# A change to a kernel

A Trainium2 kernel in Tile. Each change is traced through the code before it is run; then its result is given, and at the end why.

## The inputs

From the reference program:

~~~python
D_MODEL = 1024
BATCH = 1
SEQ = 512
DEPTH = 1
DEC_BATCH = 8
DEC_SEQ = 1
PAST_LEN = 4096
PAGE_SIZE = 128
MIX_WIDTH = D_MODEL
N_HEADS = 8
QK_NOPE = 64
QK_ROPE = 32
V_DIM = 64
MLA_WIDTH = N_HEADS * V_DIM
Q_RANK = D_MODEL // 4
KV_RANK = D_MODEL // 8
CHUNK = 128
N_CG = 8
CG_WIDTH = MIX_WIDTH - MLA_WIDTH
CG_DIM = CG_WIDTH // N_CG
D_FF = 2816
CONV_W = 3
PLE_DIM = 256
ROPE_THETA = 10000.0
EPS = 1e-6
Q_BLOCK = 128
SCALE = (QK_NOPE + QK_ROPE) ** -0.5
OFF_KV = Q_RANK
OFF_KR = Q_RANK + KV_RANK
OFF_U = OFF_KR + QK_ROPE
OFF_V = OFF_U + CG_WIDTH
IN_WIDTH = OFF_V + CG_WIDTH
kernel_name = 'hybrid_mla_chunkmlp_convffn_ple_step'
~~~

The reference program's inputs, by name, type and shape:

~~~text
x_prompt: float32 [1, 512, 1024]
x_sample: float32 [8, 1, 1024]
cache_ckv: float32 [1, 320, 128, 128]
cache_krope: float32 [1, 320, 128, 32]
state_conv: float32 [1, 8, 2, 5632]
page_table: int32 [8, 32]
p_prompt: float32 [1, 1, 512, 256]
p_sample: float32 [1, 8, 1, 256]
attn_norm_w: float32 [1, 1024]
w_in: float32 [1, 1024, 1440]
q_norm_w: float32 [1, 256]
w_uq: float32 [1, 256, 768]
q_nope_norm_w: float32 [1, 64]
q_rope_norm_w: float32 [1, 32]
kv_norm_w: float32 [1, 128]
k_rope_norm_w: float32 [1, 32]
w_uk: float32 [1, 128, 8, 64]
k_nope_norm_w: float32 [1, 64]
w_uv: float32 [1, 128, 8, 64]
w_s: float32 [1, 8, 128, 128]
b_s: float32 [1, 8, 128]
w_o: float32 [1, 1024, 1024]
ffn_norm_w: float32 [1, 1024]
w_ff_in: float32 [1, 1024, 5632]
conv_w: float32 [1, 3, 5632]
conv_b: float32 [1, 5632]
w_ff_out: float32 [1, 2816, 1024]
ple_norm_w: float32 [1, 1024]
w_ple_gate: float32 [1, 1024, 1024]
w_ple_proj: float32 [1, 256, 1024]
ple_post_norm_w: float32 [1, 1024]
~~~

## The kernel

This version passes the check below. Parts that the changes do not touch are left out, as marked.

~~~python
from contextlib import ExitStack
import concourse.bass as bass
import concourse.tile as tile
from concourse import mybir
from concourse._compat import with_exitstack
F32 = mybir.dt.float32
F32R = mybir.dt.float32r
BF16 = mybir.dt.bfloat16
I32 = mybir.dt.int32
U32 = mybir.dt.uint32
AF = mybir.ActivationFunctionType
ALU = mybir.AluOpType
AX = mybir.AxisListType
PSUM = bass.MemoryType.PSUM
D = 1024
T = 512
B = 8
NT = T + B
HT = NT // 2
DN = 64
DR = 32
DQ = DN + DR
R = 128
NPG = 32
NPOOL = 320
PAGE = 128
CGW = 512
NFF = 22
SCALE = float(DQ) ** -0.5
EPS = 1e-6
NCONST = 1389
NEG = -1.0e30
NU = 20
NW = 9
NWR = 3
NG = 10
NAT = 8
KRQ = 2
EF = 3
PF = 2
@with_exitstack
def trunk_step(ctx: ExitStack, tc: tile.TileContext, I, O):
    nc = tc.nc
    cp = ctx.enter_context(tc.tile_pool(name="cp", bufs=1))
    up = ctx.enter_context(tc.tile_pool(name="up", bufs=1))
    pmm = ctx.enter_context(tc.tile_pool(name="pmm", bufs=3, space=PSUM))
    pms = ctx.enter_context(tc.tile_pool(name="pms", bufs=2, space=PSUM))
    uid = [0]
    def nm(s):
        uid[0] += 1
        return f"{s}_{uid[0]}"
    def U(dt=F32):
        return up.tile([128, 1040], dt, tag="U", name=nm("u"), bufs=NU)
    def W(dt=F32):
        return up.tile([128, 1024], dt, tag="W", name=nm("w"), bufs=NW)
    def WR(dt=F32):
        return up.tile([128, 1024], dt, tag="WR", name=nm("wr"), bufs=NWR)
    def G(dt=F32):
        return up.tile([128, 520], dt, tag="G", name=nm("g"), bufs=NG)
    def A(dt=F32):
        return up.tile([128, 520], dt, tag="A", name=nm("a"), bufs=NAT)
    def Q(dt=F32):
        return up.tile([128, 512], dt, tag="sq", name=nm("sq"), bufs=3)
    def S(w=16, dt=F32):
        return up.tile([128, w], dt, tag=f"s{w}", name=nm("s"), bufs=10 if w == 16 else 1)
    def const(shape, dt, name):
        return cp.tile(shape, dt, tag=name, name=name)
    def mm():
        return pmm.tile([128, 2, 512], F32, tag="mm", name=nm("mm"))
    def ms():
        return pms.tile([128, 512], F32, tag="ms", name=nm("ms"))
    def u3(t, a, b):
        return t[:, 0:a * b].rearrange("p (a b) -> p a b", a=a)
    def pair(n, dt=F32):
        return [u3(U(dt), 2, NT) for _ in range(n)]
    g_at = const([128, 8], F32, "g_at")
    nc.sync.dma_start(g_at, I["g_at"])
    cst = const([128, NCONST], F32, "cst")
    off = [0]
    def take(n):
        off[0] += n
        return cst[:, off[0] - n:off[0]]
    g_ff, g_pl, g_po, g_q = take(8), take(8), take(8), take(2)
    g_kv, g_kr, g_qr = take(128), take(32), take(32)
    pid = take(1)
    g_qn, g_kn = take(1), take(1)
    rope_t = take(320).rearrange("p (t f) -> p t f", t=5)
    ident = take(128)
    trilT = take(128)
    maskf = take(128)
    cw = take(176).rearrange("p (m k) -> p m k", k=4)
    row8 = take(272)
    sel = take(8)
    sel_last = take(8)
    gqk8 = row8[:8, 0:128].rearrange("p (a d) -> p a d", a=2)
    ws8 = row8[:8, 128:144].rearrange("p (a d) -> p a d", a=2)
    eye8 = row8[:8, 144:272].rearrange("p (a d) -> p a d", a=2)
    ones = const([128, 128], F32, "ones")
    nc.vector.memset(ones, 1.0)
    inv_n = const([128, 3], F32, "inv_n")
    for i, n in enumerate((256, 128, 32)):
        nc.vector.memset(inv_n[:, i:i + 1], 1.0 / n)
    def sub(dl, src, dh, eng="v"):
        return (nc.vector if eng == "v" else nc.gpsimd).tensor_sub(dl, src, dh.bitcast(F32))
    def split(dh, dl, src, scale=None, h="a", l="v"):
        if h == "a":
            if scale is None:
                nc.scalar.copy(dh, src)
            else:
                nc.scalar.activation(dh, src, AF.Copy, scale=scale)
        else:
            nc.vector.tensor_copy(dh, src)
        if scale is None:
            sub(dl, src, dh, l)
        else:
            nc.vector.scalar_tensor_tensor(dl, src, scale, dh.bitcast(F32), op0=ALU.mult, op1=ALU.subtract)
    def mm3(out, lh, ll, rh, rl, start, stop):
        nc.tensor.matmul(out, lh, rh, start=start, stop=False)
        nc.tensor.matmul(out, lh, rl, start=False, stop=False)
        return nc.tensor.matmul(out, ll, rh, start=False, stop=stop)
    def mm_cols(out, lhsT, rhs):
        for q in range(0, 128, 32):
            r = nc.tensor.matmul(out[q:q + 32], lhsT[:, q:q + 32], rhs, start=True, stop=True, tile_position=(0, q))
        return r
    def newton(out, var, y0, t):
        nc.vector.scalar_tensor_tensor(t, var, -0.5, t, op0=ALU.mult, op1=ALU.mult)
        nc.vector.scalar_tensor_tensor(out, t, 1.5, y0, op0=ALU.add, op1=ALU.mult)
    def rsqrt_big(out, var, y0, t):
        nc.scalar.activation(y0, var, AF.Ln)
        nc.scalar.activation(y0, y0, AF.Exp, scale=-0.5)
        nc.scalar.activation(t, y0, AF.Square)
        newton(out, var, y0, t)
    def rsqrt_small(out, var, y, t):
        nc.vector.tensor_scalar(y.bitcast(I32), var.bitcast(I32), 1, None, op0=ALU.arith_shift_right)
        nc.vector.tensor_scalar(y.bitcast(I32), y.bitcast(I32), -1.0, float(0x5F3759DF), op0=ALU.mult, op1=ALU.add)
        for i in range(3):
            nc.vector.tensor_mul(t, y, y)
            newton(out if i == 2 else y, var, y, t)
    wunits = []
    wraw = []
    wsrc = {}
    wtiles = []
    def wq_add(src, w, l="v", scale=None, tile_=W, parts=1):
        cuts = [(i * w // parts, (i + 1) * w // parts) for i in range(parts)]
        wunits.append((src, l, scale or [None] * parts, tile_, cuts))
        return len(wunits) - 1
    def wload(i):
        while len(wraw) <= i:
            src, _, _, _, cuts = wunits[len(wraw)]
            wraw.append(WR())
            for a, b in cuts if len(wraw) == 1 else [(0, cuts[-1][1])]:
                nc.sync.dma_start(wraw[-1][:, a:b], src[:, a:b])
    def wget(i, ahead=3):
        while len(wtiles) < min(i + 1 + ahead, len(wunits)):
            n = len(wtiles)
            wload(n)
            _, l, scale, tile_, cuts = wunits[n]
            wh, wl = tile_(F32R), tile_(F32R)
            for (a, b), sc in zip(cuts, scale):
                split(wh[:, a:b], wl[:, a:b], wraw[n][:, a:b], scale=sc, l=l)
            wsrc[n], wraw[n] = wraw[n], None
            wtiles.append((wh, wl))
        return wtiles[i]
    k_qkr = [wq_add(I["w_qkr"][j], 832, tile_=U, parts=1 if j else 2) for j in range(4)]
    k_uq = [wq_add(I["w_uq"][j], 768, scale=[g_q[:, i:i + 1] for i in range(2)], parts=2) for j in range(2)]
    k_u = [wq_add(I["w_u"][m], 1024) for m in range(4)]
    k_v = [wq_add(I["w_v"][j], 1024) for j in range(4)]
    class Norm:
        def __init__(self):
            self.acc = None
        def add(self, src):
            q = G()
            nc.scalar.activation(q, src, AF.Square)
            if self.acc is None:
                self.acc = q
            else:
                nc.vector.tensor_add(self.acc, self.acc, q)
        def finish(self, out):
            var, y0, t = G(), G(), G()
            for b in range(2):
                bs = slice(b * HT, (b + 1) * HT)
                ps = ms()
                nc.tensor.matmul(ps[:, 0:HT], ones, self.acc[:, bs], start=True, stop=True)
                nc.vector.tensor_scalar(var[:, bs], ps[:, 0:HT], 1.0 / D, EPS, op0=ALU.mult, op1=ALU.add)
            rsqrt_big(out, var, y0, t)
    nc.scalar.preload_act_table_set("natural_log_exp_and_others")
    TOK = [(0, 128), (128, 128), (256, 128), (384, 128), (512, 8)]
    ORD = (4, 0, 1, 2, 3)
    ps = ms()
    for i in range(7):
        nc.tensor.matmul(ps[:, 0:128], ones, ones, start=True, stop=True)
    xh, xl = [], []
    zps = [mm() for _ in range(2)]
    n0 = Norm()
    wz = []
    rstd_b = const([128, NT], F32, "rstd_b")
    rtok = const([128, 5], F32, "rtok")
    nc.gpsimd.memset(rtok, 1.0)
    xs = up.tile([128, 256], F32, tag="ss", name="xs", bufs=2).rearrange("p (k t) -> p k t", k=8)
    ps4 = mm()
    def z_mm(t, j):
        if t == 4:
            for i in range(2):
                k = 2 * j + i
                q = 32 * (k % 4)
                nc.tensor.matmul(ps4[q:q + 32, 0, 0:416], xs[:, k], u3(wsrc[k_qkr[j]], 2, 416)[:, i], start=k < 4, stop=k >= 4,
                                 tile_position=(0, q))
            return
        t0, n = TOK[t]
        sl = slice(t0, t0 + n)
        wh, wl = wz[j]
        for i in range(2):
            mm3(zps[t // 2][:n, t % 2, 0:416], xh[j][:, i, sl], xl[j][:, i, sl], u3(wh, 2, 416)[:, i], u3(wl, 2, 416)[:, i],
                j == 0 and i == 0, j == 3 and i == 1)
    xr = []
    for j in range(4):
        xr.append([A(), A()])
        for i in range(2):
            nc.sync.dma_start(xr[j][i], I["xT"][j][:, i])
            if i == (j > 0):
                wload(k_qkr[j])
        if j == 1:
            nc.sync.dma_start(cst, I["cst"])
    for j in range(4):
        h_, v = pair(2, F32R)
        for i in range(2):
            g = g_at[:, 2 * j + i:2 * j + i + 1]
            nc.scalar.activation(h_[:, i], xr[j][i], AF.Copy, scale=g)
            nc.gpsimd.tensor_scalar(xs[:, 2 * j + i], xr[j][i][:, NT - 32:NT], g, None, op0=ALU.mult)
            nc.vector.scalar_tensor_tensor(v[:, i], xr[j][i], g, h_[:, i].bitcast(F32), op0=ALU.mult, op1=ALU.subtract)
        xh.append(h_)
        xl.append(v)
        wz.append(wget(k_qkr[j], 0))
        for i in range(2):
            n0.add(xr[j][i])
        xr[j] = None
        if j < 2:
            for t in ORD:
                z_mm(t, j)
    uT = [None] * 4
    def u_mm(m):
        wh, wl = wget(k_u[m], 1)
        wh, wl = u3(wh, 8, 128), u3(wl, 8, 128)
        ps = mm()
        for kt in range(8):
            j, i = kt // 2, kt % 2
            for b in range(2):
                bs = slice(b * HT, (b + 1) * HT)
                mm3(ps[:, b, 0:HT], wh[:, kt], wl[:, kt], xh[j][:, i, bs], xl[j][:, i, bs], kt == 0, kt == 7)
        uT[m] = A()
        nc.vector.tensor_mul(u3(uT[m], 2, HT), ps[:, :, 0:HT], u3(rstd_b, 2, HT))
        nc.scalar.activation(uT[m], uT[m], AF.Gelu_apprx_tanh)
    sqs = [S(), S()]
    for ssq in sqs:
        nc.gpsimd.memset(ssq, 1.0)
    zr, qlat = {}, {}
    def z_out(t):
        n = TOK[t][1]
        ssq = sqs[t in (2, 3)]
        zr[t] = G()
        if t == 4:
            nc.gpsimd.memset(zr[4][:, 0:416], 1.0)
        z = zps[t // 2][:n, t % 2, 0:416] if t < 4 else ps4[:8, 1, 0:416]
        if t == 4:
            part = Q()
            nc.scalar.copy(part[:, 0:416], ps4[:, 0, 0:416])
            nc.tensor.matmul(z, sel_last, part[:, 0:416], start=True, stop=True)
        nc.scalar.copy(zr[t][:n, 0:416], z)
        junk = Q()
        for i, (a, b) in enumerate(((0, 256), (256, 384), (384, 416))):
            k = t * 3 + i
            nc.scalar.activation(junk[:n, a:b], z[:, a:b], AF.Square, accum_out=ssq[:n, k:k + 1])
    for ts_ in ((4, 0, 1), (2, 3)):
        for t in ts_:
            for j in (2, 3):
                z_mm(t, j)
        if 4 in ts_:
            n0.finish(rstd_b)
        for t in ts_:
            z_out(t)
    ps = ms()
    for t, (t0, n) in enumerate(TOK):
        nc.tensor.matmul(ps[:n, 2 * t:2 * t + 2], rstd_b[0:1, t0:t0 + n], ones[0:1, 0:2], start=True, stop=True)
    nc.vector.tensor_copy(rtok[:, 0:4], ps[:, 0:8].rearrange("p (t a) -> p t a", a=2)[:, :, 0])
    nc.vector.tensor_copy(rtok[:8, 4:5], ps[:8, 8:9])
    rs3 = S()
    def t3(s):
        return s[:, 0:15].rearrange("p (t i) -> p t i", t=5)
    rtok3 = rtok.unsqueeze(2).to_broadcast([128, 5, 3])
    nc.vector.tensor_mul(t3(rs3), rtok3, inv_n.unsqueeze(1).to_broadcast([128, 5, 3]))
    nc.vector.tensor_mul(t3(rs3), t3(rs3), rtok3)
    wget(k_uq[1], 1)
    ctok = WR()[:, 0:640].rearrange("p (t f) -> p t f", t=5)
    cnew = const([8, 128], F32, "cnew")
    krt = const([128, 5, 32], F32, "krt")
    gq96 = const([96, 1], F32, "gq96")
    nc.vector.tensor_mul(gq96, g_qn[:96], g_kn[:96])
    nc.vector.tensor_scalar(gq96, gq96, SCALE, None, op0=ALU.mult)
    nc.vector.tensor_mul(gqk8[:, 0], gqk8[:, 0], gqk8[:, 1])
    ct = G()
    ct_h, ct_l = (up.tile([128, NT], F32R, tag="P2", name=nm("ct"), bufs=2) for _ in range(2))
    def rope_tables(dst, g):
        nc.vector.tensor_mul(dst[:, :, 0:32], rope_t[:, :, 0:32], g.unsqueeze(1).to_broadcast([128, 5, 32]))
        nc.vector.tensor_mul(dst[:, :, 32:48], rope_t[:, :, 32:48], g[:, 16:32].unsqueeze(1).to_broadcast([128, 5, 16]))
        nc.vector.tensor_mul(dst[:, :, 48:64], rope_t[:, :, 48:64], g[:, 0:16].unsqueeze(1).to_broadcast([128, 5, 16]))
    def rope(dst, src, cos, sn, a, b, eng=nc.vector):
        eng.tensor_mul(a, src, cos)
        eng.tensor_mul(b[:, :, 0:16], src[:, :, 16:32], sn[:, :, 0:16])
        eng.tensor_mul(b[:, :, 16:32], src[:, :, 0:16], sn[:, :, 16:32])
        eng.tensor_add(dst, a, b)
    rt = G()
    rt_k = rt[:, 0:320].rearrange("p (t f) -> p t f", t=5)
    rope_tables(rt_k, g_kr)
    kra = G()
    u_mm(0)
    for ts_, ssq in zip(((4, 0, 1), (2, 3)), sqs):
        y0, tt, comb = S(), S(), S()
        lo, hi = (0, 15) if 4 in ts_ else (6, 12)
        nc.vector.tensor_mul(ssq[:, lo:hi], ssq[:, lo:hi], rs3[:, lo:hi])
        nc.vector.tensor_scalar(ssq[:, lo:hi], ssq[:, lo:hi], EPS, None, op0=ALU.add)
        rsqrt_small(comb[:, lo:hi], ssq[:, lo:hi], y0[:, lo:hi], tt[:, lo:hi])
        nc.vector.tensor_mul(t3(comb)[:, lo // 3:hi // 3], t3(comb)[:, lo // 3:hi // 3],
                             rtok[:, lo // 3:hi // 3].unsqueeze(2).to_broadcast([128, (hi - lo) // 3, 3]))
        for t in ts_:
            t0, n = TOK[t]
            k = t * 3
            z = zr[t]
            nc.vector.tensor_scalar(z[:, 0:256], z[:, 0:256], comb[:, k:k + 1], None, op0=ALU.mult)
            nc.vector.scalar_tensor_tensor(ctok[:, t], z[:, 256:384], comb[:, k + 1:k + 2], g_kv, op0=ALU.mult, op1=ALU.mult)
            nc.vector.tensor_scalar(kra[:, t * 32:t * 32 + 32], z[:, 384:416], comb[:, k + 2:k + 3], None, op0=ALU.mult)
            pt_ = ms()
            for i in range(2):
                nc.tensor.transpose(pt_[:, i * 128:i * 128 + n], z[:n, i * 128:(i + 1) * 128], ident[:n, :n])
            nc.tensor.transpose(pt_[:, 256:256 + n], ctok[:n, t], ident[:n, :n])
            q = G(F32R)
            qv = q[:, 0:512].rearrange("p (a i n) -> p a i n", a=2, i=2)[:, :, :, 0:n]
            split(qv[:, 0], qv[:, 1], pt_[:, 0:256].rearrange("p (i n) -> p i n", i=2)[:, :, 0:n])
            nc.vector.tensor_copy(ct[:, t0:t0 + n], pt_[:, 256:256 + n])
            split(ct_h[:, t0:t0 + n], ct_l[:, t0:t0 + n], pt_[:, 256:256 + n])
            qlat[t] = q
    nc.gpsimd.tensor_copy(cnew, ctok[:8, 4])
    w5 = "p (t f) -> p t f"
    rope(krt, kra[:, 0:160].rearrange(w5, t=5), rt_k[:, :, 0:32], rt_k[:, :, 32:64],
         kra[:, 160:320].rearrange(w5, t=5), kra[:, 320:480].rearrange(w5, t=5))
    for nme, src in (("ckv", ctok), ("krope", krt)):
        nc.sync.dma_start(O[nme][0:T].rearrange("(t p) f -> p t f", p=128), src[:, 0:4])
        nc.sync.dma_start(O[nme][T:NT], src[:8, 4])
    wuk32 = G()
    nc.sync.dma_start(wuk32[:, 0:512], I["w_uk"])
    wukq = []
    for s in range(2):
        th, tl = (up.tile([128, 2, 260], F32R, tag="P", name=nm("wuk"), bufs=4) for _ in range(2))
        split(th[:, :, 0:256], tl[:, :, 0:256], u3(wuk32, 2, 256))
        wukq.append((th, tl))
    wuq = [wget(k_uq[j], 0) for j in range(2)]
    def h96(t, n=128):
        return t[:n, 0:768].rearrange("p (h d) -> p h d", d=DQ)
    rt = G()
    rt_q = rt[:, 0:320].rearrange("p (t f) -> p t f", t=5)
    rope_tables(rt_q, g_qr)
    qtok, ktok = {}, {}
    stg = G()
    stat, rsd, yt, yt2 = (stg[:, i * 120:i * 120 + 120].rearrange("p (t k) -> p t k", t=5) for i in range(4))
    nc.gpsimd.memset(stat, 1.0)
    for t in ORD:
        t0, n = TOK[t]
        qtok[t], ktok[t] = U(), U()
        q3, k3 = h96(qtok[t], n), h96(ktok[t], n)
        for hf in range(2):
            wh, wl = wuq[hf]
            pq = ms()
            for i in range(2):
                mm3(pq[:n, 0:384], qlat[t][:, i * 128:i * 128 + n], qlat[t][:, 256 + i * 128:256 + i * 128 + n],
                    u3(wh, 2, 384)[:, i], u3(wl, 2, 384)[:, i], i == 0, i == 1)
            hs = slice(hf * 4, hf * 4 + 4)
            nc.scalar.copy(q3[:, hs], pq[:n, 0:384].rearrange("p (h d) -> p h d", d=DQ))
            sq = Q()
            nc.scalar.activation(sq[:n, 0:384], pq[:n, 0:384], AF.Square)
            s3_ = sq[:n, 0:384].rearrange("p (h d) -> p h d", d=DQ)
            nc.vector.tensor_reduce(stat[:n, t, hf * 4:hf * 4 + 4], s3_[:, :, 0:DN], axis=AX.X, op=ALU.add)
            nc.vector.tensor_reduce(stat[:n, t, 16 + hf * 4:20 + hf * 4], s3_[:, :, DN:DQ], axis=AX.X, op=ALU.add)
        pk = ms()
        for a in range(2):
            mm3(pk[:n, a * 256:a * 256 + 256], ct_h[:, t0:t0 + n], ct_l[:, t0:t0 + n],
                wukq[0][0][:, a, 0:256], wukq[0][1][:, a, 0:256], True, True)
        nc.scalar.copy(k3[:, :, 0:DN], pk[:n].rearrange("p (h d) -> p h d", d=DN))
        sk = Q()
        nc.scalar.activation(sk[:n, 0:512], pk[:n], AF.Square)
        nc.vector.tensor_reduce(stat[:n, t, 8:16], sk[:n, 0:512].rearrange("p (h d) -> p h d", d=DN), axis=AX.X, op=ALU.add)
    u_mm(1)
    nc.vector.tensor_scalar(stat[:, :, 0:16], stat[:, :, 0:16], 1.0 / DN, EPS, op0=ALU.mult, op1=ALU.add)
    nc.vector.tensor_scalar(stat[:, :, 16:24], stat[:, :, 16:24], 1.0 / DR, EPS, op0=ALU.mult, op1=ALU.add)
    rsqrt_small(rsd, stat, yt, yt2)
    for t in ORD:
        n = TOK[t][1]
        eng = nc.gpsimd if t > 1 and t < 4 else nc.vector
        q3, k3 = h96(qtok[t], n), h96(ktok[t], n)
        eng.tensor_mul(k3[:, :, 0:DN], k3[:, :, 0:DN], rsd[:n, t, 8:16].unsqueeze(2).to_broadcast([n, 8, DN]))
        nc.scalar.copy(k3[:, :, DN:DQ], krt[:n, t:t + 1].to_broadcast([n, 8, DR]))
        eng.tensor_mul(q3[:, :, 0:DN], q3[:, :, 0:DN], rsd[:n, t, 0:8].unsqueeze(2).to_broadcast([n, 8, DN]))
        eng.tensor_mul(q3[:, :, DN:DQ], q3[:, :, DN:DQ], rsd[:n, t, 16:24].unsqueeze(2).to_broadcast([n, 8, DR]))
        ab = G()
        rope(q3[:, :, DN:DQ], q3[:, :, DN:DQ], rt_q[:n, t, 0:32].unsqueeze(1).to_broadcast([n, 8, DR]),
             rt_q[:n, t, 32:64].unsqueeze(1).to_broadcast([n, 8, DR]),
             ab[:n, 0:256].rearrange("p (h d) -> p h d", d=DR), ab[:n, 256:512].rearrange("p (h d) -> p h d", d=DR), eng)
    qs_, ks_ = qtok[4], ktok[4]
    qgT = const([96, 8, 8], F32, "qgT")
    ps = ms()
    for h in range(8):
        nc.tensor.transpose(ps[:96, h * 8:h * 8 + 8], qs_[:8, h * DQ:(h + 1) * DQ], ident[:8, :8])
    nc.vector.tensor_scalar(qgT.rearrange("p h b -> p (h b)"), ps[:96, 0:64], gq96[:, 0:1], None, op0=ALU.mult)
    nc.vector.tensor_mul(h96(ks_, 8)[:, :, 0:DN], h96(ks_, 8)[:, :, 0:DN], gqk8[:, 0:1].to_broadcast([8, 8, DN]))
    nc.vector.tensor_mul(qs_[:8, 0:768], qs_[:8, 0:768], ks_[:8, 0:768])
    snew = S()
    nc.vector.tensor_reduce(snew[:8, 0:8], h96(qs_, 8), axis=AX.X, op=ALU.add)
    nc.vector.tensor_scalar(snew[:8, 0:8], snew[:8, 0:8], SCALE, None, op0=ALU.mult)
    snall = const([128, 8, 8], F32, "snall")
    nc.gpsimd.memset(snall, NEG)
    nc.vector.tensor_mul(snall[:8], eye8[:, 0].rearrange("p (b h) -> p b h", b=8), snew[:8, 0:8].unsqueeze(1).to_broadcast([8, 8, 8]))
    nc.vector.tensor_add(snall[:8], snall[:8], eye8[:, 1].rearrange("p (b h) -> p b h", b=8))
    wukT = WR()
    nc.sync.dma_start(wukT[0:64, 0:1024], I["w_ukT"])
    ps = ms()
    for h in range(8):
        nc.tensor.matmul(ps[:, h * 8:h * 8 + 8], wukT[0:64, h * 128:(h + 1) * 128], qgT[0:64, h], start=True, stop=True)
    qtil = const([128, 8, 8], F32, "qtil")
    nc.vector.tensor_copy(qtil.rearrange("p h b -> p (h b)"), ps[:, 0:64])
    qbd = const([128, 8, 4, 8], F32, "qbd")
    nc.gpsimd.memset(qbd, 0.0)
    for j in range(4):
        nc.scalar.copy(qbd[32 * j:32 * j + 32, :, j, :], qgT[64:96].rearrange("p h b -> p b h"))
    bsb = G()
    for i in range(2):
        nc.sync.dma_start(bsb[64 * i:64 * i + 64, 0:512], I["bs2"][i:i + 1].to_broadcast([64, 512]))
    for m in (2, 3):
        u_mm(m)
    sgr = pair(2)
    vg = {}
    def v_out(t, ps):
        n = TOK[t][1]
        vg[t] = G()
        nc.scalar.activation(vg[t][:n, 0:512], ps, AF.Gelu_apprx_tanh, scale=rtok[:n, t:t + 1])
    def v_mm(t):
        t0, n = TOK[t]
        sl = slice(t0, t0 + n)
        ps = mm()[:n, 0]
        for j in range(4):
            wh, wl = wget(k_v[j], 3 - j)
            for i in range(2):
                mm3(ps, xh[j][:, i, sl], xl[j][:, i, sl], u3(wh, 2, 512)[:, i], u3(wl, 2, 512)[:, i],
                    j == 0 and i == 0, j == 3 and i == 1)
        v_out(t, ps)
    def mix(t):
        t0, n = TOK[t]
        v = vg[t]
        if t == 3:
            nc.sync.dma_start(O["vp"], v[:, 0:512])
        if t == 4:
            nc.sync.dma_start(O["vs"], v[:8, 0:512])
            mx = G()
            m3 = mx[:8, 0:512].rearrange("p (g d) -> p g d", g=8)
            nc.vector.tensor_mul(m3, v[:8, 0:512].rearrange("p (g d) -> p g d", g=8), ws8[:, 0].unsqueeze(2).to_broadcast([8, 8, 64]))
            nc.vector.tensor_add(m3, m3, ws8[:, 1].unsqueeze(2).to_broadcast([8, 8, 64]))
            ps = ms()
            for gp in range(4):
                nc.tensor.transpose(ps[:, gp * 8:gp * 8 + 8], mx[:8, gp * 128:(gp + 1) * 128], ident[:8, :8])
            for gp in range(4):
                nc.vector.tensor_mul(sgr[gp // 2][:, gp % 2, T:NT], ps[:, gp * 8:gp * 8 + 8], uT[gp][:, T:NT])
            return
        vh, vl = Q(F32R), Q(F32R)
        split(vh, vl, v[:, 0:512])
        ps = mm()
        for gp in range(4):
            o = ps[:, gp // 2, (gp % 2) * 256:(gp % 2) * 256 + 256]
            gs = slice(gp * 128, gp * 128 + 128)
            rs = slice(gp * 256, gp * 256 + 256)
            mm3(o, vh[:, gs], vl[:, gs], wsh[:, rs], wsl[:, rs], True, True)
        mt = G()
        mv = u3(mt, 4, 128)
        for i in range(2):
            pr = slice(64 * i, 64 * i + 64)
# ... lines 482 to 487 left out
    pts = const([1, 256], I32, "pts")
    nc.sync.dma_start(pts, I["pt"])
    ptq = const([128, 64], I32, "ptq")
    for j in range(4):
        nc.sync.dma_start(
            ptq[32 * j:32 * j + 32], I["pt4"][j:j + 1].to_broadcast([32, 64]))
    idx = const([128, 64], I32, "idx")
# ... lines 495 to 497 left out
    def s_load_group(b, g):
# ... lines 499 to 520 left out
        for j in range(4):
            page_dma.append(nc.sync.dma_start(pv[:, j], I["pages"][bass.ds(rs[j], 1)].rearrange("a p f -> (a p) f")))
    def page_tile(b, g):
        if b == 0 or (b > 1 and g in (1, 4, 7)):
            return W()
        return U()
    def s_load(b):
        for g in range(8):
            s_load_group(b, g)
# ... lines 530 to 538 left out
        def v_step():
            cs = slice(hp * 128, hp * 128 + 128)
            ps = ms()
            for t in range(4):
                ts_ = slice(t * 128, t * 128 + 128)
                nc.tensor.matmul(ps[:, ts_], ct[:, ts_], wuv[:, cs], start=True, stop=True)
            v = G()
            nc.scalar.copy(v[:, 0:512], ps)
            pq_[hp][0] = v
        def t_step(c, w):
            h = 2 * hp + c
            src, sc = ((qtok, gq96), (ktok, None))[w]
            ps = ms()
            for t in range(4):
                nc.tensor.transpose(ps[:96, t * 128:(t + 1) * 128], src[t][:, h * DQ:(h + 1) * DQ], ident)
            th, tl = (A(F32R), A(F32R)) if c else (G(F32R), G(F32R))
            split(th[:96, 0:512], tl[:96, 0:512], ps[:96], scale=None if sc is None else sc[:, 0:1])
            qk[2 * c + w] = (th, tl)
# ... lines 557 to 593 left out
    def pa_out(hp, qb):
        pt_, v = pst.pop((hp, qb)), pq_[hp][0]
        qs = slice(qb * 128, qb * 128 + 128)
        po = ms()
        for k in range(qb + 1):
            ks = slice(k * 128, k * 128 + 128)
            nc.tensor.matmul(po[:, 0:256], v[:, ks], pt_[:, k * 256:k * 256 + 256], start=(k == 0), stop=(k == qb))
        for c in range(2):
            pr = slice(64 * c, 64 * c + 64)
            nc.scalar.copy(atr[hp // 2][pr, hp % 2, qs], po[pr, c * 128:c * 128 + 128])
# ... lines 604 to 620 left out
    def s_page(q):
        n, j = q // 4, q % 4
        b, g = n // 8, n % 8
        if j == 0:
# ... lines 625 to 627 left out
            if g == 0:
                ss = up.tile([128, 256], F32, tag="ss", name=nm("ss"), bufs=2)
                raw = up.tile([128, 256], F32, tag="raw", name=nm("raw"), bufs=2)
                sc = up.tile([128, 288], F32, tag="sc", name=nm("sc"), bufs=2)
# ... lines 632 to 659 left out
    def s_softmax(b):
# ... lines 661 to 666 left out
        def act(*args, **kw):
            with tc.issue_after(squares[-1].ins):
                exps.append(nc.scalar.activation(*args, **kw))
        bst[b] = (scp, psum)
        hold = {}
        def after_keys(f):
            with tc.issue_after(kmms[-1].ins):
                f()
        def mx_t():
            hold["t"] = ms()
            after_keys(lambda: nc.tensor.transpose(hold["t"][:8, 0:128], m1[:, 0:8], ident))
        def mx_all():
            nc.vector.tensor_reduce(m2[:8, 0:1], hold["t"][:8, 0:128], axis=AX.X, op=ALU.max)
            nc.vector.tensor_scalar(m2[:8, 8:16], ident[:8, 0:8], m2[:8, 0:1], None, op0=ALU.mult)
        def mx_b():
            after_keys(lambda: nc.tensor.matmul(hold["t"][:, 128:136], ones[:8], m2[:8, 8:16], start=True, stop=True))
        return [
            lambda: nc.gpsimd.tensor_scalar(ss, ss, 1.0 / DN, EPS, op0=ALU.mult, op1=ALU.add),
# ... lines 685 to 699 left out
    def s_pv(b):
        scp, psum = bst.pop(b)
        pg = pages.pop(b)[1]
        po = ms()
        for c in range(32):
            q = 32 * (c % 4)
            nc.tensor.matmul(po[q:q + 32, 0:128], scp[:, c * 8:c * 8 + 32], pg[c // 4][:, c % 4, 128:256],
                             start=(c < 4), stop=(c >= 29), tile_position=(0, q))
        nc.tensor.matmul(po[0:32, 0:128], scp[:8, 256:288], cnew, start=False, stop=True, tile_position=(0, 0))
        bst[b] = (po, psum)
    def s_out(b):
        po, psum = bst.pop(b)
        ol = Q()[:, 0:128]
        with tc.issue_after(squares[-1].ins):
            nc.scalar.copy(ol, po[:, 0:128])
        bst[b] = (ol, psum)
    def s_fin(b):
        ol, psum = bst.pop(b)
        pt_ = ms()
        with tc.issue_after(kmms[-1].ins):
            mm_cols(pt_[:, 0:8], ol, sel)
        mm_cols(pt_[:, 8:16], ones, psum[:, 0:8])
        rc = S()
        nc.vector.reciprocal(rc[:, 0:8], pt_[:, 8:16])
        nc.vector.tensor_mul(olT[:, :, b], pt_[:, 0:8], rc[:, 0:8])
    cur, steps = [0], []
    def split_all(tiles, l):
        hs, ls = [], []
        for v in tiles:
            hs += pair(1, F32R)
            ls += pair(1, F32R)
            split(hs[-1], ls[-1], v, l=l)
        return hs, ls
    def s_pages(k):
        for _ in range(k):
            s_page(cur[0])
            cur[0] += 1
            if steps and cur[0] % 32 > 3:
                f = steps.pop(0)
                if f:
                    f()
    v_mm(4)
    wsr = W()
    nc.sync.dma_start(wsr[:, 0:1024], I["wsT"])
    nc.vector.tensor_mul(u3(wsr, 8, 128), u3(wsr, 8, 128), trilT.unsqueeze(1).to_broadcast([128, 8, 128]))
    wsh, wsl = WR(F32R), WR(F32R)
# ... lines 746 to 759 left out
    wuv = G()
    nc.sync.dma_start(wuv[:, 0:512], I["w_uv"])
    s_load(0)
    s_split(0)
# ... lines 764 to 788 left out
    THIRDS = [(0, 8), (8, 8), (16, 6)]
# ... lines 790 to 800 left out
    while cur[0] < 256:
# ... lines 802 to 813 left out
        if n == 63:
            wget(k_o[0], 3)
            x = pair(4)
            for j in range(4):
                nc.sync.dma_start(x[j], I["xT"][j])
    def halves(v):
        return v.rearrange("p (b t) -> p b t", b=2)
# ... lines 821 to 854 left out
    def wkt(k, nk):
        return [u3(w, nk, 128) for w in wget(k)]
    def proj_kt(ps, w, acts, kts, nk):
        for kt in kts:
            ah, al = acts(kt)
            for b in range(2):
                bs = slice(b * HT, (b + 1) * HT)
                mm3(ps[b][:, 0:HT], w[0][:, kt], w[1][:, kt], ah[:, bs], al[:, bs], kt == 0, kt == nk - 1)
    def proj(k, acts, nk):
        ps = mm()
        proj_kt((ps[:, 0], ps[:, 1]), wkt(k, nk), acts, range(nk), nk)
        return ps
    def proj_two(ks, acts, nk):
        ps, w = [], []
        for k in ks:
            w.append(wkt(k, nk))
            ps.append(mm())
            proj_kt((ps[-1][:, 0], ps[-1][:, 1]), w[-1], acts, range(nk - 1), nk)
        for p_, w_ in zip(ps, w):
            proj_kt((p_[:, 0], p_[:, 1]), w_, acts, [nk - 1], nk)
        return ps
    def proj_apart(k, acts, nk):
        w = wkt(k, nk)
        ps = [ms(), ms()]
        for b in range(2):
            bs = slice(b * HT, (b + 1) * HT)
            for kt in range(nk):
                ah, al = acts(kt)
                mm3(ps[b][:, 0:HT], w[0][:, kt], w[1][:, kt], ah[:, bs], al[:, bs], kt == 0, kt == nk - 1)
        return ps
    nf_ = Norm()
    hnh, hnl = [], []
    def ff_in(m, xv):
        if m % 2 == 0:
            hnh.extend(pair(1, F32R))
            hnl.extend(pair(1, F32R))
        split(hnh[m // 2][:, m % 2], hnl[m // 2][:, m % 2], xv, scale=g_ff[:, m:m + 1])
        nf_.add(xv)
    for i in range(4, 8):
        o_half(i, ath, atl, ff_in)
    hist = WR()
    nc.sync.dma_start(hist[:, 0:704], I["hist"])
    hb = up.tile([128, 44, 8], F32, tag="P2", name="hb", bufs=2)
    convb = up.tile([128, 44, 10], F32, tag="P2", name="convb", bufs=2)
    h4 = hist[:, 0:704].rearrange("p (m k b) -> p m k b", k=2, b=8)
    nc.sync.dma_start(O["convh"], h4[:, :, 1])
    nc.vector.tensor_mul(hb, h4[:, :, 0], cw[:, :, 0:1].to_broadcast([128, 44, 8]))
    hb2 = G()
    hb2v = hb2[:, 0:352].rearrange("p (m b) -> p m b", b=8)
    nc.vector.tensor_mul(hb2v, h4[:, :, 1], cw[:, :, 1:2].to_broadcast([128, 44, 8]))
    nc.vector.tensor_add(hb, hb, hb2v)
    nc.vector.tensor_add(hb, hb, cw[:, :, 3:4].to_broadcast([128, 44, 8]))
    NA = 4
    abuf = []
    for i in range(NA):
        t = up.tile([128, NT + 2], F32, tag="P", name=nm("abuf"), bufs=4)
        nc.gpsimd.memset(t[:, 0:2], 0.0)
        abuf.append(t)
    acnt = [0]
    def hn(kt):
        return hnh[kt // 2][:, kt % 2], hnl[kt // 2][:, kt % 2]
    def ff_half(m, ps):
        a = abuf[acnt[0] % NA]
        acnt[0] += 1
        nc.vector.tensor_mul(halves(a[:, 2:]), ps[:, :, 0:HT], halves(rstd_b))
        c = A()
        nc.scalar.activation(c[:, 0:T], a[:, 2:T + 2], AF.Identity, scale=cw[:, m, 2:3], bias=cw[:, m, 3:4])
        nc.vector.scalar_tensor_tensor(c[:, 0:T], a[:, 1:T + 1], cw[:, m, 1:2], c[:, 0:T], op0=ALU.mult, op1=ALU.add)
        nc.vector.scalar_tensor_tensor(c[:, 0:T], a[:, 0:T], cw[:, m, 0:1], c[:, 0:T], op0=ALU.mult, op1=ALU.add)
        nc.vector.scalar_tensor_tensor(c[:, T:NT], a[:, T + 2:NT + 2], cw[:, m, 2:3], hb[:, m], op0=ALU.mult, op1=ALU.add)
        nc.scalar.copy(convb[:, m], a[:, T:NT + 2])
        return c
    np_, ne = Norm(), Norm()
    e = []
    def e_mm(m):
        wh, wl = (w[:, 0:1024].rearrange("p (m k c) -> p m k c", m=4, k=2)[:, m % 4] for w in wget(k_pp[m // 4]))
        ps = mm()
        for kt in range(2):
            for b in range(2):
                bs = slice(b * HT, (b + 1) * HT)
                mm3(ps[:, b, 0:HT], wh[:, kt], wl[:, kt], peh[:, kt, bs], pel[:, kt, bs], kt == 0, kt == 1)
        e.append(up.tile([128, NT], F32, tag="P", name=nm("e"), bufs=4) if m < 4 else A())
        nc.scalar.copy(halves(e[m]), ps[:, :, 0:HT])
        ne.add(e[m])
    hph, hpl = [], []
    for th, (f0, nf) in enumerate(THIRDS):
        acth, actl = pair(nf // 2, F32R), pair(nf // 2, F32R)
        for f in range(nf):
            if th == 2 and f == 3:
                peh, pel = pair(2, F32R)
                for i in range(2):
                    pe = A()
                    nc.sync.dma_start(pe, I["peT"][:, i])
                    split(peh[:, i], pel[:, i], pe)
            ks = k_fi[f0 + f], k_fi[NFF + f0 + f]
            pg, pu = proj_two(ks, hn, 8) if f0 + f == 0 else (proj(k, hn, 8) for k in ks)
            if f0 + f == 0:
                nc.scalar.preload_act_table_set("natural_log_exp_and_others")
                nf_.finish(rstd_b)
            g = ff_half(f0 + f, pg)
            u_ = ff_half(NFF + f0 + f, pu)
            nc.scalar.activation(g, g, AF.Silu)
            nc.vector.tensor_mul(g, g, u_)
            split(acth[f // 2][:, f % 2], actl[f // 2][:, f % 2], g)
        if th == 2:
            for m in range(EF):
                e_mm(m)
        def act(kt):
            return acth[kt // 2][:, kt % 2], actl[kt // 2][:, kt % 2]
        first = proj_two([k_fo[th, m] for m in range(2)], act, nf)
        for m in range(8):
            ps = first[m] if m < 2 else proj(k_fo[th, m], act, nf)
            xv = x[m // 2][:, m % 2]
            nc.vector.tensor_add(halves(xv), halves(xv), ps[:, :, 0:HT])
            if th == 2:
                if m % 2 == 0:
                    hph += pair(1, F32R)
                    hpl += pair(1, F32R)
                split(hph[m // 2][:, m % 2], hpl[m // 2][:, m % 2], xv, scale=g_pl[:, m:m + 1])
                np_.add(xv)
                if m + EF < 8:
                    e_mm(m + EF)
    nc.sync.dma_start(O["conv"], convb)
    for m in range(8):
        ps = (proj if m < 7 else proj_apart)(k_pg[m], lambda kt: (hph[kt // 2][:, kt % 2], hpl[kt // 2][:, kt % 2]), 8)
        if m == 0:
            nc.scalar.preload_act_table_set("natural_log_exp_and_others")
            np_.finish(rstd_b)
            rse = G()
            ne.finish(rse)
        ev, xv = e[m], x[m // 2][:, m % 2]
        nc.vector.scalar_tensor_tensor(ev, ev, g_po[:, m:m + 1], rse, op0=ALU.mult, op1=ALU.mult)
        for b in range(2) if m == 7 else (slice(0, 2),):
            def part(v):
                return halves(v)[:, b]
            sg = A()
            nc.vector.tensor_mul(part(sg), ps[b][:, 0:HT] if m == 7 else ps[:, b, 0:HT], part(rstd_b))
            nc.scalar.activation(part(sg), part(sg), AF.Sigmoid)
            nc.vector.tensor_mul(part(sg), part(sg), part(ev))
            nc.vector.tensor_add(part(sg), part(sg), part(xv))
            nc.sync.dma_start(halves(O["yT"][m])[:, b], part(sg))
def _layout(inp):
    import numpy as np
    f = np.float32
    g = {k: np.asarray(v) for k, v in inp.items()}
    ac = np.ascontiguousarray
    def tiles(w):
        k, m = w.shape
        return ac(w.reshape(k // 128, 128, m // 128, 128).transpose(2, 1, 0, 3))
    def vec(v):
        return v.reshape(-1, 128).T
    a = {}
    xx = np.concatenate([g["x_prompt"][0], g["x_sample"][:, 0]], 0)
    a["xT"] = ac(xx.T.reshape(4, 2, 128, NT).transpose(0, 2, 1, 3))
    half = DR // 2
    inv = np.power(f(10000.0), -np.arange(half, dtype=f) * f(2.0 / DR)).astype(f)
    tab = np.zeros((128, 5, 64), f)
    for t in range(5):
        pos = (np.arange(128) + 128 * t if t < 4 else np.full(128, NPG * PAGE)).astype(f)
        ang = (pos[:, None] * inv[None]).astype(f)
        c, s = np.cos(ang).astype(f), np.sin(ang).astype(f)
        tab[:, t] = np.concatenate([c, c, -s, s], 1)
    def over(r, n=128):
        return np.broadcast_to(np.reshape(r, (1, -1)), (n, np.size(r)))
    def col(v):
        return np.concatenate([v, np.ones(128 - v.size, f)])[:, None]
    a["g_at"] = ac(vec(g["attn_norm_w"][0]))
    e8 = np.repeat(np.eye(8, dtype=f), 8, 1)
    row8 = np.zeros((128, 272), f)
    row8[:8] = np.concatenate([over(g["q_nope_norm_w"][0], 8), over(g["k_nope_norm_w"][0], 8), over(g["w_s"][0, :, 0, 0], 8),
                               over(g["b_s"][0, :, 0], 8), e8, np.where(e8 > 0, 0.0, NEG).astype(f)], 1)
    cw = np.stack([vec(g["conv_w"][0, 0]), vec(g["conv_w"][0, 1]), vec(g["conv_w"][0, 2]), vec(g["conv_b"][0])], 2)
    a["cst"] = np.concatenate(
        [vec(g["ffn_norm_w"][0]), vec(g["ple_norm_w"][0]), vec(g["ple_post_norm_w"][0]),
         vec(g["q_norm_w"][0]), over(g["kv_norm_w"][0]), over(g["k_rope_norm_w"][0]), over(g["q_rope_norm_w"][0]),
         (np.arange(128) % 32).astype(f)[:, None], col(g["q_nope_norm_w"][0]), col(g["k_nope_norm_w"][0]),
         tab.reshape(128, 320), np.eye(128, dtype=f), np.triu(np.ones((128, 128), f)),
         np.where(np.tril(np.ones((128, 128))) > 0, 0.0, NEG).astype(f), cw.reshape(128, 176), row8,
         np.tile(np.eye(32, 8, dtype=f), (4, 1)), np.tile(np.eye(32, 8, -24, dtype=f), (4, 1))], 1)
    a["pt"] = g["page_table"].reshape(1, 256)
    a["pt4"] = ac(g["page_table"].reshape(64, 4).T)
    a["hist"] = ac(g["state_conv"][0].transpose(2, 1, 0).reshape(44, 128, 2, 8).transpose(1, 0, 2, 3).reshape(128, 704))
    w = g["w_in"][0]
    a["w_qkr"] = ac(w[:, 0:416].reshape(4, 2, 128, 416).transpose(0, 2, 1, 3).reshape(4, 128, 832))
    a["w_u"] = tiles(w[:, 416:928]).reshape(4, 128, 1024)
    a["w_v"] = ac(w[:, 928:1440].reshape(4, 2, 128, 512).transpose(0, 2, 1, 3).reshape(4, 128, 1024))
    a["w_uq"] = ac(g["w_uq"][0].reshape(2, 128, 2, 384).transpose(2, 1, 0, 3).reshape(2, 128, 768))
    a["w_uk"] = ac(g["w_uk"][0].reshape(128, 512))
    a["w_ukT"] = ac(g["w_uk"][0].transpose(2, 1, 0).reshape(64, 1024))
    a["w_uv"] = ac(g["w_uv"][0].reshape(128, 512))
    a["wsT"] = ac(g["w_s"][0].transpose(2, 0, 1).reshape(128, 1024))
    a["bs2"] = ac(g["b_s"][0].reshape(4, 2, 128).transpose(1, 0, 2).reshape(2, 512))
    c = g["cache_ckv"][0]
    a["pages"] = ac(np.concatenate([c.transpose(0, 2, 1), c], 2))
    a["krT"] = ac(g["cache_krope"][0].transpose(0, 2, 1).reshape(NPOOL * DR, PAGE))
    wo = g["w_o"][0]
    a["w_o"] = ac(np.concatenate(
        [tiles(h).reshape(4, 2, 128, 512).transpose(0, 2, 1, 3).reshape(4, 128, 1024) for h in (wo[512:], wo[:512])]))
    a["w_ffi"] = tiles(g["w_ff_in"][0]).reshape(44, 128, 1024)
    wo = g["w_ff_out"][0]
    for i, (f0, nf) in enumerate([(0, 8), (8, 8), (16, 6)]):
        a[f"w_ffo{i}"] = tiles(wo[f0 * 128:(f0 + nf) * 128]).reshape(8, 128, nf * 128)
    pe = np.concatenate([g["p_prompt"][0, 0], g["p_sample"][0, :, 0]], 0)
    a["peT"] = ac(pe.T.reshape(2, 128, NT).transpose(1, 0, 2))
    a["w_pp"] = ac(tiles(g["w_ple_proj"][0]).reshape(2, 4, 128, 256).transpose(0, 2, 1, 3).reshape(2, 128, 1024))
    a["w_pg"] = tiles(g["w_ple_gate"][0]).reshape(8, 128, 1024)
    return a
_OUTS = {"yT": (8, 128, NT), "ckv": (NT, R), "krope": (NT, DR), "vp": (128, CGW), "vs": (8, CGW),
         "conv": (128, 44, 10), "convh": (128, 44, 8)}
def kernel(**inputs):
    import numpy as np
    import concourse.bacc as _bacc
    from concourse.bass_utils import run_bass_kernel_spmd as _run
    arrays = _layout(inputs)
    nc = _bacc.Bacc("TRN2", target_bir_lowering=False, num_devices=1)
    I = {k: nc.dram_tensor(k, v.shape, mybir.dt.from_np(v.dtype), kind="ExternalInput").ap() for k, v in arrays.items()}
    O = {k: nc.dram_tensor("out_" + k, s, F32, kind="ExternalOutput").ap() for k, s in _OUTS.items()}
    I["w_ffo"] = [I["w_ffo0"], I["w_ffo1"], I["w_ffo2"]]
    with tile.TileContext(nc) as tc:
        trunk_step(tc, I, O)
    res = _run(nc, [arrays], core_ids=[0]).results[0]
    r = {k: np.asarray(res["out_" + k]) for k in _OUTS}
    y = r["yT"].reshape(D, NT).T
    conv = r["conv"].transpose(2, 1, 0).reshape(10, 2 * NFF * 128)
    convh = r["convh"].transpose(2, 1, 0).reshape(8, 2 * NFF * 128)
    ac = np.ascontiguousarray
    return (
        ac(y[None, :T]), ac(y[T:, None]),
        ac(r["ckv"][None, None, :T]), ac(r["krope"][None, None, :T]),
        ac(r["ckv"][None, T:, None]), ac(r["krope"][None, T:, None]),
        ac(r["vp"][None, None]), ac(r["vs"][None, :, None]),
        ac(conv[None, None, 0:2]), ac(np.stack([convh, conv[2:10]], 1)[None]),
    )
~~~

## The check

Each version is built for the chip and then run in the instruction-level simulator with its race detector on. The run must end, and the outputs must be finite and agree with the reference within bounds. A version can fail by a data race, a semaphore race, a deadlock, NaN or inf, wrong values, a read of memory that it has not written, or a refusal by the build. The simulator fills memory that was never written with NaN and refuses most reads of bytes that still belong to an earlier tile. Tile gives a tile its slot at its first write; tiles of one tag take their slots in the order in which the code first writes them, while other ready work may be reordered; a deadlock over slots is found when the kernel is built.

## Change 1, to the kernel above

~~~diff
--- before.py
+++ after.py
@@ -29,6 +29,7 @@
 SCALE = float(DQ) ** -0.5
 EPS = 1e-6
 NCONST = 1389
+NEARLY = 685
 NEG = -1.0e30
 NU = 20
 NW = 9
@@ -86,12 +87,13 @@
     g_qn, g_kn = take(1), take(1)
     rope_t = take(320).rearrange("p (t f) -> p t f", t=5)
     ident = take(128)
+    sel = take(8)
+    sel_last = take(8)
+    assert off[0] == NEARLY
     trilT = take(128)
     maskf = take(128)
     cw = take(176).rearrange("p (m k) -> p m k", k=4)
     row8 = take(272)
-    sel = take(8)
-    sel_last = take(8)
     gqk8 = row8[:8, 0:128].rearrange("p (a d) -> p a d", a=2)
     ws8 = row8[:8, 128:144].rearrange("p (a d) -> p a d", a=2)
     eye8 = row8[:8, 144:272].rearrange("p (a d) -> p a d", a=2)
@@ -219,8 +221,7 @@
             nc.sync.dma_start(xr[j][i], I["xT"][j][:, i])
             if i == (j > 0):
                 wload(k_qkr[j])
-        if j == 1:
-            nc.sync.dma_start(cst, I["cst"])
+    nc.sync.dma_start(cst[:, 0:NEARLY], I["cst"][:, 0:NEARLY])
     for j in range(4):
         h_, v = pair(2, F32R)
         for i in range(2):
@@ -308,6 +309,7 @@
         eng.tensor_mul(b[:, :, 0:16], src[:, :, 16:32], sn[:, :, 0:16])
         eng.tensor_mul(b[:, :, 16:32], src[:, :, 0:16], sn[:, :, 16:32])
         eng.tensor_add(dst, a, b)
+    nc.sync.dma_start(cst[:, NEARLY:], I["cst"][:, NEARLY:])
     rt = G()
     rt_k = rt[:, 0:320].rearrange("p (t f) -> p t f", t=5)
     rope_tables(rt_k, g_kr)
@@ -1028,9 +1030,9 @@
         [vec(g["ffn_norm_w"][0]), vec(g["ple_norm_w"][0]), vec(g["ple_post_norm_w"][0]),
          vec(g["q_norm_w"][0]), over(g["kv_norm_w"][0]), over(g["k_rope_norm_w"][0]), over(g["q_rope_norm_w"][0]),
          (np.arange(128) % 32).astype(f)[:, None], col(g["q_nope_norm_w"][0]), col(g["k_nope_norm_w"][0]),
-         tab.reshape(128, 320), np.eye(128, dtype=f), np.triu(np.ones((128, 128), f)),
-         np.where(np.tril(np.ones((128, 128))) > 0, 0.0, NEG).astype(f), cw.reshape(128, 176), row8,
-         np.tile(np.eye(32, 8, dtype=f), (4, 1)), np.tile(np.eye(32, 8, -24, dtype=f), (4, 1))], 1)
+         tab.reshape(128, 320), np.eye(128, dtype=f),
+         np.tile(np.eye(32, 8, dtype=f), (4, 1)), np.tile(np.eye(32, 8, -24, dtype=f), (4, 1)), np.triu(np.ones((128, 128), f)),
+         np.where(np.tril(np.ones((128, 128))) > 0, 0.0, NEG).astype(f), cw.reshape(128, 176), row8], 1)
     a["pt"] = g["page_table"].reshape(1, 256)
     a["pt4"] = ac(g["page_table"].reshape(64, 4).T)
     a["hist"] = ac(g["state_conv"][0].transpose(2, 1, 0).reshape(44, 128, 2, 8).transpose(1, 0, 2, 3).reshape(128, 704))
~~~

### Trace

1. The diff, hunk by hunk.
 - `NEARLY = 685` is a new constant.
 - `sel` and `sel_last` move ahead of `trilT` in the `take` sequence, and an assert is added. This alters column offsets in `cst`.
 - The full `cst` load inside the `xr` loop, at `j == 1`, goes. A load of `cst[:, 0:NEARLY]` follows the loop.
 - A load of `cst[:, NEARLY:]` is placed after `def rope`, ahead of `rt = G()`.
 - `_layout` reorders the concatenation of `a["cst"]`.
 - No PSUM bank, pool tag or hand-written semaphore is touched. `cst` stays one [128, 1389] tile.

2. Offsets. `g_ff, g_pl, g_po, g_q` end at 26. `g_kv` ends at 154, `g_kr` at 186, `g_qr` at 218, `pid` at 219 and `g_qn, g_kn` at 221. `rope_t` ends at 541, `ident` at 669, `sel` at 677 and `sel_last` at 685. The assert therefore holds. Then `trilT` is 685:813, `maskf` 813:941, `cw` 941:1117 and `row8` 1117:1389, which equals `NCONST`.

3. Does the host array agree? After `np.eye(128)` come the two `np.tile(...)` blocks of 8 columns, then `np.triu`, the mask, `cw.reshape(128, 176)` and `row8`. That is the same order and the same widths, 1389 in all. The layout hunk closes here.

4. The two DMAs. Their extents are 685 and 704 fp32 columns over 128 partitions, the same on both sides and in bounds, with a contiguous last dim. Both go out on `nc.sync`, a plain HWDGE copy. The operands are legal.

5. Is any early column read before the first load? Before that load the code issues the `ones`, `inv_n`, `rtok` and `xs` setup, the seven warm-up matmuls on `ones`, and the `xr` and `wload` DMAs. `wload` only moves raw weights. The scales taken from `g_q` in `wq_add` are access patterns, read later by `split` inside `wget(k_uq[1], 1)`. The j loop scales by `g_at`, which has its own tile and load. `sel_last` is first read in `z_out(4)`, after the load, and it lies in 677:685. `gq96` reads `g_qn` and `g_kn`, columns 219:221. All of these follow the first load in program order, and the language tracks RAW on tile accesses, so each read waits for it.

6. Are late columns (685:1389) read before the second load? The lines between the two loads have to be walked. The `z_mm`/`z_out` block uses `sel_last`; the `rtok` and `rs3` lines use `inv_n`; `wget(k_uq[1], 1)` uses `g_q`. Then come `gq96` and:
 `nc.vector.tensor_mul(gqk8[:, 0], gqk8[:, 0], gqk8[:, 1])`
 This line stands before `ct = G()`, `def rope_tables` and `def rope`. The second load comes after `def rope`. `gqk8` is `row8[:8, 0:128]`, that is `cst[0:8, 1117:1245]`, with halves 1117:1181 and 1181:1245. Both halves lie above 685.

7. Who has written `cst[0:8, 1117:1245]` by then? Only `cst[:, 0:685]` has been loaded, and no memset touches `cst`. The removed line `nc.sync.dma_start(cst, I["cst"])` was the earlier writer of these bytes. So VectorE reads 128 never-written columns on 8 partitions.

8. Can scheduling put the second load first? The multiply reads and writes those columns and is traced before the load, which writes them. The tracked dependences are therefore WAR and WAW from the multiply to the load, and the load must wait for the multiply. No schedule gives the multiply loaded data.

9. What follows if the read were tolerated? The fill is NaN, so `gqk8[:, 0]` holds NaN for a while. Then the second load overwrites columns 685:1389, and `gqk8[:, 0]` becomes the plain `q_nope_norm_w` without its product with `k_nope_norm_w`. The later use, `nc.vector.tensor_mul(h96(ks_, 8)[:, :, 0:DN], ..., gqk8[:, 0:1]...)`, would compute `snew` without the key weight. That is finite but altered, so the NaN does not persist into this path.

10. Remaining late readers. `eye8` is read at `snall`, `ws8` in `mix`, `trilT` at `wsr`, and `cw` at `hb` and in `ff_half`. All of them are issued after the second load. `maskf` has no reader among the printed lines; the score code is partly left out. `rope_tables(rt_k, g_kr)` uses early columns only.

11. Weighing. The offsets, host layout and early readers are consistent. The `gqk8` multiply is the one fault, and it is certain on every schedule: its operands are read before anything has written them. The lost product and passing NaN of step 9 come after that read. The forecast is a failure by a read of never-written memory at the `gqk8` multiply.

Verdict before the run: it reads memory that it has not written, or goes out of bounds (chance of passing: 3 in 100).

### Result

The version read memory that it had not written, or went out of bounds.

~~~text
RuntimeError: Attempt to read data for sbuf tensor cst_69 (id: 7) accessed memory that's uninitialized
~~~

## Trying a fix

Steps 6 to 8 found this fault: the uninitialized read of sbuf tensor `cst_69` is the `gqk8` product, traced ahead of the load of `cst[:, NEARLY:]`. A repair has to place that load before the product and keep the split; moving the product after the load does the same with one line.

~~~diff
--- before.py
+++ after.py
@@ -298,5 +298,4 @@
     nc.vector.tensor_mul(gq96, g_qn[:96], g_kn[:96])
     nc.vector.tensor_scalar(gq96, gq96, SCALE, None, op0=ALU.mult)
-    nc.vector.tensor_mul(gqk8[:, 0], gqk8[:, 0], gqk8[:, 1])
     ct = G()
     ct_h, ct_l = (up.tile([128, NT], F32R, tag="P2", name=nm("ct"), bufs=2) for _ in range(2))
@@ -311,4 +310,5 @@
         eng.tensor_add(dst, a, b)
     nc.sync.dma_start(cst[:, NEARLY:], I["cst"][:, NEARLY:])
+    nc.vector.tensor_mul(gqk8[:, 0], gqk8[:, 0], gqk8[:, 1])
     rt = G()
     rt_k = rt[:, 0:320].rearrange("p (t f) -> p t f", t=5)
~~~

The product now follows the load that writes columns 1117 to 1244, so it waits for loaded data, and its result is no longer overwritten. Its only printed reader, the product with `ks_`, comes much later. No tile, tag or slot order changes. What remains is a reader of a late column in the left-out lines, but those all stand after the second load. A pass is very likely. Chance of passing: 95 in 100.

The patched version passed the check.

The run confirms that the order load, then product passes; it was not run on a chip. The patch cures the fault: the product reads loaded columns and its result is no longer overwritten. It adds no order beyond that data dependence, and the split, the new layout and the load's place all stay. Moving the load's line ahead of the product would give the same order.

## Why change 1 failed

The rule comes from the code and the message: the load that writes bytes of `cst` must be traced ahead of each instruction that reads them. In the passing kernel `nc.sync.dma_start(cst, I["cst"])` at `j == 1` gave the `gqk8` product that order.

A chip would be harmed too (not run): the multiply would work on stale bytes, then the load would replace its result. `gqk8[:, 0]` would hold the query weight alone, so `snew` would lose the key weight; the result differs unless those weights are 1.

The trace in hindsight. Step 6 decided it by walking the lines between the two loads and finding the `gqk8` multiply; step 7 fixed that nothing had written its columns, and step 8 that no schedule could put the load first. The offsets of step 2 recount correctly, and the two loads are 685 and 704 columns wide.

The result settles that the read stops the run before the lost product of step 9, which stays not run. The remark on `maskf` in step 10 leaves its reader to left-out lines; the verdict does not rest on it.

To carry over. When one constant load is split and its tail moved later, map every sliced view to its column range and check each read traced between the old and new load positions, including in-place products that the late load would overwrite.
